# A change to a kernel

A Trainium2 kernel in Tile. Each change is traced through the code before it is run; then its result is given, and at the end why.

## The inputs

From the reference program:

~~~python
D_MODEL = 1024
BATCH = 1
SEQ = 512
DEPTH = 1
PLE_DIM = 256
N_ATT_HEADS = 8
ATT_HEAD_DIM = 64
ATT_WIDTH = N_ATT_HEADS * ATT_HEAD_DIM
KV_RANK = 128
N_IDX_HEADS = 8
IDX_HEAD_DIM = 64
TOPK_MAX = 256
Q_BLOCK = 128
D_CONV = 512
CONV_GROUPS = 8
CONV_K = 3
D_FF = 2816
FFN_CONV_K = 3
N_BRANCHES = 2
LN_EPS = 1e-5
DEEPNORM_ALPHA = (2.0 * DEPTH) ** 0.25
DEEPNORM_BETA = (8.0 * DEPTH) ** -0.25
IN_SPLITS = (ATT_WIDTH, KV_RANK, N_IDX_HEADS * IDX_HEAD_DIM, IDX_HEAD_DIM, N_IDX_HEADS,
             D_CONV, D_CONV, D_CONV, D_MODEL, D_MODEL)
IN_WIDTH = sum(IN_SPLITS)
kernel_name = "hybrid_dsa_shortconv_convffn_deepnorm_ple"
_drawn_inputs = setup_inputs
def setup_inputs(seed: int = 0) -> dict:
    key = jax.random.key(seed)
    ks = iter(jax.random.split(key, 40))
    f32 = jnp.float32
    def nrm(shape, scale):
        return jax.random.normal(next(ks), shape, f32) * scale
    def gain(shape):
        return 1.0 + 0.02 * jax.random.normal(next(ks), shape, f32)
    def bias(shape):
        return 0.02 * jax.random.normal(next(ks), shape, f32)
    L = DEPTH
    beta = DEEPNORM_BETA
    return {
        "x": jax.random.normal(next(ks), (BATCH, SEQ, D_MODEL), f32),
        "p": jax.random.normal(next(ks), (DEPTH, BATCH, SEQ, PLE_DIM), f32),
        "ln_emb_g": gain((D_MODEL,)),
        "ln_emb_b": bias((D_MODEL,)),
        "w_in": nrm((L, D_MODEL, IN_WIDTH), D_MODEL ** -0.5),
        "b_gate": bias((L, N_BRANCHES, D_MODEL)),
        "kv_norm_g": gain((L, KV_RANK)),
        "w_uk": nrm((L, N_ATT_HEADS, KV_RANK, ATT_HEAD_DIM), KV_RANK ** -0.5),
        "w_uv": nrm((L, N_ATT_HEADS, KV_RANK, ATT_HEAD_DIM), KV_RANK ** -0.5 * beta),
        "k_idx_ln_g": gain((L, IDX_HEAD_DIM)),
        "k_idx_ln_b": bias((L, IDX_HEAD_DIM)),
        "mix_conv_w": nrm((L, CONV_K, D_CONV), CONV_K ** -0.5),
        "mix_conv_b": bias((L, D_CONV)),
        "w_br_att": nrm((L, ATT_WIDTH, D_MODEL), ATT_WIDTH ** -0.5 * beta),
        "w_br_conv": nrm((L, D_CONV, D_MODEL), D_CONV ** -0.5 * beta),
        "w_o": nrm((L, D_MODEL, D_MODEL), D_MODEL ** -0.5 * beta),
        "ln1_g": gain((L, D_MODEL)),
        "ln1_b": bias((L, D_MODEL)),
        "w_ffn_up": nrm((L, D_MODEL, 2 * D_FF), D_MODEL ** -0.5),
        "ffn_conv_w": nrm((L, FFN_CONV_K, 2 * D_FF), FFN_CONV_K ** -0.5),
        "ffn_conv_b": bias((L, 2 * D_FF)),
        "w_ffn_down": nrm((L, D_FF, D_MODEL), D_FF ** -0.5 * beta),
        "w_ple_gate": nrm((L, D_MODEL, D_MODEL), D_MODEL ** -0.5),
        "b_ple_gate": bias((L, D_MODEL)),
        "w_ple": nrm((L, PLE_DIM, D_MODEL), PLE_DIM ** -0.5 * beta),
        "ln2_g": gain((L, D_MODEL)),
        "ln2_b": bias((L, D_MODEL)),
    }
def setup_inputs(seed=0):
    import zlib
    import numpy as np
    out = dict(_drawn_inputs(seed))
    spreads = {}
    factors = {'ln_emb_g': 2.675,
     'ln_emb_b': 2.842,
     'b_gate': 8.0,
     'kv_norm_g': 8.0,
     'w_uk': 3.701,
     'w_uv': 2.835,
     'k_idx_ln_g': 8.0,
     'k_idx_ln_b': 8.0,
     'mix_conv_b': 38.811,
     'w_br_att': 2.845,
     'ln1_g': 2.821,
     'ln1_b': 2.809,
     'ffn_conv_b': 7.129,
     'b_ple_gate': 64.0,
     'ln2_g': 7.835,
     'ln2_b': 7.848}
    for name, (base, spread) in spreads.items():
        noise = np.random.default_rng([zlib.crc32(name.encode()), seed]).standard_normal(out[name].shape)
        drawn = base * np.exp(spread * noise) if base else spread * noise
        out[name] = jnp.asarray(drawn.astype(out[name].dtype))
    for name, factor in factors.items():
        out[name] = (out[name] * factor).astype(out[name].dtype)
    return out
~~~

## The kernel

This version passes the check below. Parts that the changes do not touch are left out, as marked.

~~~python
from contextlib import ExitStack
import concourse.bass as bass
import concourse.tile as tile
from concourse import mybir
from concourse._compat import with_exitstack
from concourse.masks import make_identity
F32 = mybir.dt.float32
F32R = mybir.dt.float32r
AF = mybir.ActivationFunctionType
OP = mybir.AluOpType
P = 128
S = 512
D = 1024
NB = S // P
# ... lines 15 to 31 left out
class Chunk:
    def __init__(self, k, src, resident=False, lo="v", after=0, cols=1024, lead=None):
        self.k, self.src, self.resident, self.lo_eng, self.after = k, src, resident, lo, after
        self.cols = slice(*cols) if isinstance(cols, tuple) else slice(0, cols)
        self.lead = k.LEAD if lead is None else lead
# ... lines 37 to 39 left out
    def dma(self):
        self.raw = self.k.wpool.tile([P, 1024], F32, name=f"wr{self.n}", tag="wr", bufs=self.k.RAW)
        self.k.nc.sync.dma_start(self.raw[:, self.cols], self.src[:, self.cols])
    def split(self):
        k, nc = self.k, self.k.nc
        if self.resident:
            self.hi = k.k4(f"wh{self.n}", F32R)
            self.lo = k.k4(f"wl{self.n}", F32R)
        else:
            self.hi = k.wpool.tile([P, 1024], F32R, name=f"wh{self.n}", tag="wh", bufs=k.WHL)
            self.lo = k.wpool.tile([P, 1024], F32R, name=f"wl{self.n}", tag="wl", bufs=k.WHL)
        hi, lo, raw = (t[:, self.cols] for t in (self.hi, self.lo, self.raw))
        nc.scalar.copy(hi, raw)
        k.low(self.lo_eng, lo, raw, hi)
class Kern:
    RAW = 4
    WHL = 4
    LEAD = 3
    NK4 = 28
    SIDE_NS = 3600
    SUM_AT = 30
    ATT_AT = (-2, 0, 2, 4, 6, 7, 8, 10, 12, 13, 14)
    def __init__(self, ctx, tc, a, out):
        self.ctx, self.tc, self.nc, self.a, self.out = ctx, tc, tc.nc, a, out
        self._n = 0
        self.wpool = ctx.enter_context(tc.tile_pool(name="wpool", bufs=1))
# ... lines 66 to 70 left out
    def counter(self):
        self._n += 1
        return self._n
    def k4(self, name, dt=F32, shape=(P, 1024)):
        return self.main.tile(list(shape), dt, name=name, tag="k4", bufs=self.NK4)
# ... lines 76 to 82 stand in the diff
            t = self.ps("xT")
# ... lines 84 to 95 stand in the diff
        return self.psum.tile([P, 512], F32, name=f"{name}_{self.counter()}", tag="ps", bufs=8)
    def sm(self, name, shape, dt=F32, bufs=1):
        return self.small.tile(list(shape), dt, name=f"{name}_{self.counter()}", tag=name, bufs=bufs)
    def low(self, eng, lo, raw, hi):
        (self.nc.vector if eng == "v" else self.nc.gpsimd).tensor_tensor(lo, raw, hi.bitcast(F32), op=OP.subtract)
    def evac_split(self, hi, lo, src):
        self.nc.scalar.copy(hi, src)
        self.nc.vector.tensor_tensor(lo, src, hi.bitcast(F32), op=OP.subtract)
    def evac_split_by_pool(self, name, hi, lo, src):
        t = self.k2(name)
        self.nc.scalar.copy(t, src)
        self.nc.scalar.copy(hi, src)
        self.nc.gpsimd.tensor_tensor(lo, t, hi.bitcast(F32), op=OP.subtract)
# ... lines 109 to 113 left out
    def mm3_pair(self, heads, qs, n):
        for qp, kp in ((0, 0), (0, 1), (1, 0)):
            for o, q, k, half in heads:
                rows = slice(half * 64, half * 64 + 64)
                self.nc.tensor.matmul(o, q[rows, qp, qs], k[rows, kp, :n], start=qp + kp == 0, stop=qp == 1)
        return [x[0] for x in heads]
    def rstd(self, var):
        nc = self.nc
        v = self.sm("veps", [P, 1], bufs=4)
        nc.vector.tensor_scalar(v, var, EPS, None, op0=OP.add)
# ... lines 124 to 129 left out
    def ln_stats(self, z, st=None, halves=(0, 1)):
        nc = self.nc
        if st is None:
# ... lines 133 to 136 left out
    def ln_aggr(self, st):
# ... lines 138 to 142 left out
        nc.vector.tensor_scalar(nm, mv[:, 0:1], -1.0, None, op0=OP.mult)
        nmr = self.sm("nmr", [P, 1], bufs=4)
        nc.gpsimd.tensor_tensor(nmr, nm, r, op=OP.mult)
        return mv, r, nmr
# ... lines 147 to 153 left out
    def setup(self):
        nc, a = self.nc, self.a
        self.xb = [self.k4(f"x{b}") for b in range(NB)]
        self.pT = self.k4("pT", F32, (P, 2, S))
        self.wple = self.k4("wple", F32, (P, 2, 512))
        self.wx_raw = [self.k4(f"wxr{i}", F32, (P, 4, 200)) for i in range(2)]
# ... lines 160 to 168 left out
        for b in range(2, NB):
# ... lines 170 to 177 left out
        self.tri = self.k4("tri", F32, (P, S))
# ... lines 179 to 185 left out
        for b in range(1, NB):
            self.madd[b] = self.sm(f"madd{b}", [P, (b + 1) * P])
    def start(self):
# ... lines 189 to 229 left out
        def low(g, q):
            hi, lo = (self.hTt[q][:, :, i, 256 * g:256 * g + 256] for i in range(2))
            nc.vector.tensor_tensor(lo, hx[g, q], hi.bitcast(F32), op=OP.subtract)
        def ple(b):
            o = self.ps("ple")
            tb = slice(b * P, (b + 1) * P)
# ... lines 236 to 246 left out
        def small_proj(b, between=None):
            o = self.ps("ckv")[:, :400]
            tb = slice(b * P, (b + 1) * P)
# ... lines 250 to 262 left out
        def small_norm(bs):
# ... lines 264 to 281 left out
            def rest():
                for i, b in enumerate(bs):
# ... lines 284 to 287 left out
                    for k in range(2):
                        nc.vector.scalar_tensor_tensor(kn[:, k], kn[:, 2], r[:, 1, i:i + 1], self.kib,
                                                       op0=OP.mult, op1=OP.add)
                    cn = self.sm("cn", [P, R], bufs=4)
                    nc.vector.scalar_tensor_tensor(cn, o[:, :R], r[:, 0, i:i + 1], self.kvg, op0=OP.mult, op1=OP.mult)
                    nc.scalar.copy(self.ckn[:, 0, b], cn)
# ... lines 294 to 296 left out
        def small_T(b):
# ... lines 298 to 300 left out
            tb = slice(b * P, (b + 1) * P)
            nc.tensor.transpose(self.ck_ps[:, tb], cn, self.ident)
            nc.tensor.transpose(self.ki_ps[:, tb], kn[:, :2].rearrange("p a d -> p (a d)"), self.ident)
# ... lines 304 to 329 left out
        self.advance(0, 1)
# ... lines 331 to 337 left out
        self.advance(0, 2)
# ... lines 339 to 353 left out
        self.advance(0, 4)
# ... lines 355 to 358 left out
        self.advance(0, 5)
        rest()
        for b in range(NB):
# ... lines 362 to 364 left out
        def finish():
            self.ckT = self.k4("ckT", F32R, (P, 2, S))
            self.kiT = self.k4("kiT", F32R, (P, 2, S))
            for b in range(NB):
                small_T(b)
            self.evac_split(self.kiT[:, 0], self.kiT[:, 1], self.ki_ps)
            self.evac_split(self.ckT[:, 0], self.ckT[:, 1], self.ck_ps)
        self.small_keys = finish
    def fm(self, chunk, n=slice(0, S), nm="fm", o=None):
        o = self.ps(nm)[:, :n.stop - n.start] if o is None else o
        w = [t.rearrange("p (k m) -> p k m", k=KC) for t in (chunk.hi, chunk.lo)]
        for c in range(KC):
            self.mm3(o, w[0][:, c], w[1][:, c], self.hT[c][:, 0, n], self.hT[c][:, 1, n],
                     c == 0, c == KC - 1)
        return o
    def plan(self):
        nc, a = self.nc, self.a
# ... lines 382 to 387 stand in the diff
            self.chunks.append(c)
            return c
        def step(fn, ws=()):
            i = len(self.steps)
            for w in ws:
                if w.need is None:
                    w.need = i
                w.last = i
            self.steps.append(fn)
        def wa(i, **kw):
            return chunk(a["w_a"][i], **kw)
        self.qiT, self.qaT = [], []
        LATE = slice(P, S)
        def qidx(j, w):
            def f():
                o = self.fm(w, LATE, "qi")
                t = self.k4(f"qi{j}", F32R, (P, 2, S - P))
                self.evac_split(t[:, 0], t[:, 1], o)
                self.qiT.append(t)
            return f
        def qatt(j, w):
            def f():
                o = self.fm(w, nm="qa")
                t = self.k4(f"qa{j}", F32R, (P, 2, S))
                self.evac_split_by_pool(f"qac{j}", t[:, 0], t[:, 1], o)
                self.qaT.append(t)
            return f
        self.first_half = []
        def in_halves(fn, w):
            ab = [slice(0, 256), slice(256, S)]
# ... lines 418 to 423 left out
            self.first_half.append(first)
            return second
        self.score = {}
        def scores(b, heads):
            SB = (b + 1) * P
            if b not in self.score:
                self.score[b] = self.k4(f"score{b}", F32, (P, SB))
            sc = self.score[b]
            os = self.mm3_pair([(self.ps("raw")[:, :SB], self.qiT[h // 2], self.kiT, h % 2) for h in heads],
                               slice((b - 1) * P, b * P), SB)
            for h, o in zip(heads, os):
                rl = self.k2(f"rl{b}_{h}")[:, :SB]
                nc.scalar.activation(rl, o, AF.Relu, scale=SCALE)
                prev = self.tri[:, S - SB:] if h == 0 else sc
                nc.vector.scalar_tensor_tensor(sc, rl, self.widx[b][:, h:h + 1], prev,
                                               op0=OP.mult, op1=OP.add)
        def topk(b):
# ... lines 441 to 450 left out
            nc.vector.tensor_scalar(self.madd[b], cur, LIMIT, DROP, op0=OP.is_ge, op1=OP.mult)
            self.ready.add(b)
            yield SB
        def topks():
            for b in range(1, NB):
# ... lines 456 to 460 left out
        def uk_prep():
            raw = self.k2("wuk_raw")
            nc.scalar.dma_start(raw, a["w_uk"])
            self.wuk = self.k4("wuk", F32R, (P, 2, 512))
            nc.scalar.copy(self.wuk[:, 0], raw)
            nc.gpsimd.tensor_tensor(self.wuk[:, 1], raw, self.wuk[:, 0].bitcast(F32), op=OP.subtract)
        def kproj():
            for j in range(4):
                o = self.ps("kT")
                js = slice(j * P, (j + 1) * P)
                self.mm3(o, self.wuk[:, 0, js], self.wuk[:, 1, js], self.ckT[:, 0], self.ckT[:, 1], True, True)
                t = self.k4(f"kT{j}", F32R, (P, 2, S))
                self.evac_split(t[:, 0], t[:, 1], o)
                self.kT.append(t)
        self.olat = {}
        self.attT = []
        def att_a(g, b):
            SB = (b + 1) * P
            qs = slice(b * P, (b + 1) * P)
# ... lines 480 to 512 left out
        def att_c(g, b, pTs):
# ... lines 514 to 518 left out
            tb = slice(b * P, (b + 1) * P)
# ... lines 520 to 536 left out
            def f():
                if n - 3 in (3, 7):
                    att_d((n - 3) // 4)
                if 0 <= n - 2 < len(seq):
                    g, b = seq[n - 2]
                    att_c(g, b, self.att_state.pop(("b", n - 2)))
                if 0 <= n - 1 < len(seq):
                    g, b = seq[n - 1]
                    self.att_state["b", n - 1] = att_b(g, b, self.att_state.pop(("a", n - 1)))
                if 0 <= n < len(seq):
                    g, b = seq[n]
                    while b not in self.ready:
                        next(self.side)
                    self.att_state["a", n] = att_a(g, b)
# ... lines 551 to 553 left out
        def conv_sb(dst, src, wcol, bcol, tap):
# ... lines 555 to 558 left out
            nc.vector.scalar_tensor_tensor(dst[:, 2:], src[:, :S - 2], v[:, wcol:wcol + 1], dst[:, 2:],
                                           op0=OP.mult, op1=OP.add)
        def conv_mix(dst, src, j):
            v = self.vec
            w = [v[:, NV_MW + j + 4 * i:NV_MW + j + 4 * i + 1] for i in range(3)]
            nc.scalar.activation(dst, src, AF.Identity, bias=v[:, NV_MB + j:NV_MB + j + 1], scale=w[2])
            for i in (1, 0):
# ... lines 566 to 568 left out
                nc.gpsimd.tensor_tensor(dst[:, 2 - i:], dst[:, 2 - i:], t[:, :n], op=OP.add)
        def cvc(o, j):
            t = self.k2(f"cvc{j}")
            nc.scalar.copy(t, o)
            self.cv["c"] = t
        def cvx(o, j):
            u = self.k2(f"cvu{j}")
            nc.vector.tensor_tensor(u, o, self.cv["c"], op=OP.mult)
# ... lines 577 to 579 left out
        def cvb(o, j):
            y = self.k2(f"cvy{j}")
            nc.vector.tensor_tensor(y, o, self.cv["t"], op=OP.mult)
            d = self.k4(f"cvT{j}", F32R, (P, 2, S))
            nc.scalar.copy(d[:, 0], y)
            nc.gpsimd.tensor_tensor(d[:, 1], y, d[:, 0].bitcast(F32), op=OP.subtract)
            self.cvT.append(d)
        fns = dict(c=cvc, x=cvx, b=cvb)
        def conv(kind, j, w):
            def f():
                fns[kind](self.fm(w, nm="cv"), j)
# ... lines 591 to 593 left out
        def gate(j, which, w):
            def f():
                o = self.fm(w, nm="gt")
                if which == 0:
                    self.gs[j] = [None, o]
                    return
                pa, pc = self.gs[j][1], o
                if j < 2:
                    s = [self.k2(f"sig{j}{i}") for i in range(2)]
                else:
                    t = self.k4(f"sig{j}", F32, (P, 2, S))
                    s = [t[:, 0], t[:, 1]]
                for i, src in ((0, pa), (1, pc)):
                    col = NV_GATE + 8 * i + j
                    nc.scalar.activation(s[i], src, AF.Sigmoid, bias=self.vec[:, col:col + 1])
                self.gs[j] = s
            return f
        def branch(jj, which, w):
            src = (self.attT, self.cvT)[which]
            def f():
                wh, wl = (t.rearrange("p (j k m) -> p j k m", j=2, k=4) for t in (w.hi, w.lo))
                for i in range(2):
                    j = 2 * jj + i
                    s = self.gs[j]
                    o = self.ps("br")
                    for c in range(4):
                        self.mm3(o, wh[:, i, c], wl[:, i, c], src[c][:, 0], src[c][:, 1], c == 0, c == 3)
                    nc.vector.tensor_tensor(s[which], o, s[which], op=OP.mult)
                    if which == 0:
                        nc.vector.tensor_tensor(s[0], s[0], s[1], op=OP.add)
                        d = self.k4(f"mT{j}", F32R, (P, 2, S))
                        nc.scalar.copy(d[:, 0], s[0])
                        nc.gpsimd.tensor_tensor(d[:, 1], s[0], d[:, 0].bitcast(F32), op=OP.subtract)
                        self.mT.append(d)
                        del self.gs[j]
            return f
        def tok_mm(o, w, kk, act, b, start, stop, n=slice(0, 512)):
            tb = slice(b * P, (b + 1) * P)
            wh, wl = (t.rearrange("p (k n) -> p k n", k=2)[:, kk, n] for t in (w.hi, w.lo))
            nc.tensor.matmul(o, act[:, 0, tb], wh, start=start, stop=False)
            nc.tensor.matmul(o, act[:, 0, tb], wl, start=False, stop=False)
            nc.tensor.matmul(o, act[:, 1, tb], wh, start=False, stop=stop)
        def wb(i, **kw):
            return chunk(a["w_b"][i], **kw)
        def and_scores(j, fn):
            def f():
                fn()
                if j < 0:
                    self.small_keys()
                    return
                for b in (3, 2, 1):
                    scores(b, range(2 * j, 2 * j + 2))
            return f
        early = [(wa(8 + i, lo="pv"[i], resident=True), kind) for i, kind in enumerate("cx")]
        for w, kind in early:
            w.second = in_halves(lambda o, kind=kind: fns[kind](o, 0), w)
        for j in range(4):
            fn = qidx(j, w := wa(j))
            step(and_scores(j - 2, fn) if j else fn, [w])
        for i, (w, kind) in enumerate(early):
# ... lines 654 to 661 stand in the diff
            def f():
                fn()
                kproj()
            return f
        at_first = len(self.steps)
        order = [("b", 0)] + [("q", j) for j in range(4)] + [(kind, j) for j in range(1, 4) for kind in "cxb"]
        att_at = {len(order) + at: n for n, at in enumerate(self.ATT_AT)}
        order += [("g", 0, 0), ("g", 0, 1), ("g", 1, 0), ("g", 1, 1), ("r", 0, 1),
                  ("g", 2, 0), ("g", 2, 1), ("g", 3, 0), ("g", 3, 1), ("r", 1, 1), ("g", 4, 0), ("g", 4, 1),
                  ("g", 5, 0), ("g", 5, 1), ("r", 2, 1), ("r", 0, 0), ("r", 1, 0), ("r", 2, 0)]
# ... lines 672 to 681 stand in the diff
                fn = qatt(o[1], w)
            else:
                w = wa(8 + 3 * o[1] + "cxb".index(o[0]), lo="p")
                fn = conv(*o, w)
# ... lines 686 to 688 left out
            n = att_at.get(i)
            if n is not None:
                fn = with_att(n, fn)
            if n == 4:
                uv = chunk(a["w_uv"], resident=True)
                ws.append(uv)
            step(fn, ws)
# ... lines 696 to 702 stand in the diff
            self.bcast("ln_emb_g", D, ge)
            self.bcast("ln_emb_b", D, be)
            for t in (ge, be):
                nc.scalar.mul(t, t, ALPHA)
            for b in range(NB):
                t = self.k4(f"hr{b}")
                nc.sync.dma_start(t, self.hdram[b])
                nc.gpsimd.tensor_tensor(t, t, ge, op=OP.mult)
                nc.gpsimd.tensor_tensor(t, t, be, op=OP.add)
                self.hr.append(t)
        def ln1_load():
            self.g1, self.b1 = self.k4("g1"), self.k4("b1")
            self.bcast("ln1_g", D, self.g1)
            self.bcast("ln1_b", D, self.b1)
        self.preps.setdefault(at_first + max(att_at) + 2, []).append(res_load)
        self.acc = {}
        def wo_half0(kk, w):
            def f():
                if kk == 0:
                    ln1_load()
                    for b in range(NB):
                        self.acc[b] = self.ps("wo")
                for i in range(2):
                    for b in range(NB):
                        tok_mm(self.acc[b], w, i, self.mT[2 * kk + i], b, kk == 0 and i == 0, kk == 3 and i == 1)
                if kk == 3:
                    self.st1 = {}
                    for b in range(NB):
                        z = self.hr[b]
                        nc.vector.tensor_tensor(z[:, :512], self.acc[b], z[:, :512], op=OP.add)
                        self.st1[b] = self.ln_stats(z, halves=(0,))
            return f
        def ln1(b):
            z = self.hr[b]
            mv, r, nmr = self.ln_aggr(self.st1[b])
            nc.vector.scalar_tensor_tensor(z, z, mv[:, 0:1], self.g1, op0=OP.subtract, op1=OP.mult)
            nc.vector.scalar_tensor_tensor(z, z, r, self.b1, op0=OP.mult, op1=OP.add)
            self.h1.append(z)
# ... lines 741 to 747 stand in the diff
                for kk in range(4):
                    for i in range(2):
                        tok_mm(o, ws[kk], i, self.mT[2 * kk + i], b, kk == 0 and i == 0, kk == 3 and i == 1)
                z = self.hr[b]
                nc.vector.tensor_tensor(z[:, 512:], o, z[:, 512:], op=OP.add)
                self.ln_stats(z, self.st1[b], halves=(1,))
                ln1(b)
                if b >= 1:
                    ln1_T(b - 1)
            return f
        for kk in range(4):
            w = wb(kk)
            step(wo_half0(kk, w), [w])
        ws = [wb(4 + kk, resident=kk > 1, lo="p" if kk > 1 else "v") for kk in range(4)]
        for b in range(NB):
            step(wo_half1(b, ws), ws)
        def ple1(pc, w):
            def f():
                self.pw = [[self.k4(f"pw{h}{i}", F32, (P, 2, 512)) for i in range(2)] for h in range(2)]
                for i in range(2):
                    nc.sync.dma_start(self.pw[0][i], self.pwdram[i].rearrange("p (b n) -> p b n", b=2))
                act = [[t.rearrange("p (k t) -> p k t", k=2)[:, k] for t in (pc.hi, pc.lo)] for k in range(2)]
                for b in range(NB):
                    tb = slice(b * P, (b + 1) * P)
                    o = self.ps("ple")
                    for k in range(2):
                        wh, wl = (t.rearrange("p (k n) -> p k n", k=2)[:, k] for t in (w.hi, w.lo))
                        self.mm3(o, act[k][0][:, tb], act[k][1][:, tb], wh, wl, k == 0, k == 1)
                    nc.scalar.copy(self.pw[1][b // 2][:, b % 2], o)
            return f
        pc, w = chunk(a["p_T"]), wb(9)
        step(ple1(pc, w), [pc, w])
        at_ple = len(self.steps)
        def ple_gate(half, b, ws):
            def f():
                if half == 0 and b == 0:
                    self.bpg = self.k4("bpg")
                    self.bcast("b_ple_gate", D, self.bpg)
                o = self.ps("pg")
                for kk in range(4):
                    for i in range(2):
                        tok_mm(o, ws[kk], i, self.hT[2 * kk + i], b, kk == 0 and i == 0, kk == 3 and i == 1)
                rest = gated(half, b, o)
                if b == 0:
                    ln1_T(3)
                rest()
            return f
        def gated(half, b, o):
            hs = slice(half * 512, half * 512 + 512)
            s = self.k2(f"pg{half}{b}")
            nc.vector.tensor_tensor(s, o, self.bpg[:, hs], op=OP.add)
            nc.scalar.activation(s, s, AF.Sigmoid)
            pw = self.pw[half][b // 2][:, b % 2]
            nc.gpsimd.tensor_tensor(pw, s, pw, op=OP.mult)
            h = self.h1[b][:, hs]
            return lambda: nc.vector.scalar_tensor_tensor(h, h, ALPHA, pw, op0=OP.mult, op1=OP.add)
        def ple_gate1(kk, w):
            def f():
                if kk == 0:
                    self.acc = {b: self.ps("pg") for b in range(NB)}
                for b in range(NB):
                    for i in range(2):
                        tok_mm(self.acc[b], w, i, self.hT[2 * kk + i], b, kk == 0 and i == 0, kk == 3 and i == 1)
                if kk == 3:
                    for r in [gated(1, b, self.acc[b]) for b in range(NB)]:
                        r()
            return f
        ws = [wb(10 + kk, resident=True, lo="p") for kk in range(4)]
        for b in range(NB):
            step(ple_gate(0, b, ws), ws)
        for kk in range(4):
            w = wb(14 + kk)
            step(ple_gate1(kk, w), [w])
# ... lines 821 to 824 left out
        def slot(tiles, i, name, dt=F32):
            if i % 4 == 0:
                tiles.append(self.k4(f"{name}{i // 4}", dt, (P, 4, 256)))
            return tiles[i // 4][:, i % 4]
        def conv_up(j, which, o):
# ... lines 830 to 832 left out
            if which == 0:
                self.ff[j] = t
                self.later.append(lambda: nc.scalar.activation(t, t, AF.Silu))
            else:
                self.later.append(lambda: parts(j, self.ff.pop(j), t))
        def do_later():
# ... lines 839 to 841 left out
        def parts(j, g, t):
# ... lines 843 to 848 left out
            v.tensor_tensor(first, g[:, :256], t[:, :256], op=OP.mult)
            v.tensor_tensor(second, g[:, 256:], t[:, 256:], op=OP.mult)
            if late:
                v.tensor_tensor(p["T2"], p["T1"], second, op=OP.subtract)
                v.tensor_tensor(p["T3"], second, p["T3"], op=OP.subtract)
                nc.gpsimd.tensor_tensor(p["T4"], p["T2"], first, op=OP.add)
            else:
                hi, lo = (slot(x, i, n, F32R) for x, n in zip(self.split["B11"], ("B11h", "B11l")))
                nc.scalar.copy(hi, first)
                nc.gpsimd.tensor_tensor(p["T1"], second, first, op=OP.subtract)
                v.tensor_tensor(lo, first, hi.bitcast(F32), op=OP.subtract)
        def ffn(j, which, w):
            def f():
                o = self.fm(w, nm="ff")
                do_later()
                conv_up(j, which, o)
# ... lines 865 to 871 left out
            def f():
                if i == 0:
                    nc.sync.dma_start(wsum[j][0][:, :512], u[:, :512])
                    nc.sync.dma_start(wsum[j][0][:, 512:], g[:, :512])
                else:
                    nc.sync.dma_start(wsum[j][1][:, :512], g[:, 512:])
                    nc.sync.dma_start(wsum[j][1][:, 512:], g[:, :512])
            return f
        def weight_add(j, i):
            u, (s0, s1) = a["w_a"][37 + 2 * j], wsum[j]
# ... lines 882 to 887 stand in the diff
                t, x, y, minus = ((b11, b11, b12, False), (b12, b22, b12, False),
                                  (b22, b11, b22, True), (b21, b22, b21, True))[n]
                if minus:
                    nc.vector.scalar_tensor_tensor(t, x, -1.0, y, op0=OP.mult, op1=OP.subtract)
                else:
                    nc.vector.tensor_tensor(t, x, y, op=OP.subtract)
            return f
        def row_parts(n):
            def f():
                b = self.hblock[((0, 0), (0, 1), (1, 1), (1, 0))[n]]
                hi, lo = (self.k4(f"hs{x}{n}", F32R, (P, 4, 256)) for x in "hl")
                nc.scalar.copy(hi, b)
                nc.vector.tensor_tensor(lo, b, hi.bitcast(F32), op=OP.subtract)
                self.hsum[n] = [(hi[:, c], lo[:, c]) for c in range(4)]
            return f
        self.hsum = {}
        def block_mm(o, w, at, rows, start, stop):
            wh, wl = (t.rearrange("p (k m) -> p k m", k=KC)[:, 4 * at:4 * at + 4] for t in (w.hi, w.lo))
# ... lines 906 to 910 left out
        def by_blocks(j, n, w):
            def rows(g, h):
                return [(self.hT[4 * g + c][:, 0, 256 * h:256 * h + 256], self.hT[4 * g + c][:, 1, 256 * h:256 * h + 256])
                        for c in range(4)]
            def f():
                if n == 0:
                    self.blocks[j] = [self.ps("ffb")[:, :256] for _ in range(3)] + [self.k2(f"c{i}{j}") for i in range(2)]
                x, y, z, cg, cu = self.blocks[j]
                A, B = slice(0, 256), slice(256, 512)
                if n == 0:
                    block_mm(x, w, 0, rows(0, 0), True, False)
                    nc.scalar.copy(cg[:, A], x)
                    block_mm(y, w, 1, rows(1, 0), True, True)
                    nc.vector.tensor_tensor(cg[:, A], cg[:, A], y, op=OP.add)
                elif n == 1:
                    block_mm(z, w, 0, self.hsum[0], True, False)
                    nc.scalar.mul(cu[:, B], z, -1.0)
                    block_mm(x, w, 1, self.hsum[2], False, False)
                    nc.scalar.copy(cg[:, B], x)
                    do_later()
                elif n == 2:
                    block_mm(z, w, 0, rows(1, 1), False, True)
                    nc.vector.tensor_tensor(cg[:, B], cg[:, B], z, op=OP.add)
                    block_mm(x, w, 1, self.hsum[1], False, False)
                    nc.vector.tensor_tensor(cu[:, B], cu[:, B], x, op=OP.subtract)
                    conv_up(j, 0, cg)
                else:
                    block_mm(x, w, 1, self.hsum[3], False, True)
                    nc.scalar.mul(cu[:, A], x, -1.0)
                    del self.blocks[j]
                    conv_up(j, 1, cu)
            return f
# ... lines 943 to 949 left out
                "abcd": lambda i: sd["acd"][i]}
        def sum_copy(n, i):
            return lambda: nc.sync.dma_start(sd[n][i], wd[base[n], i])
        def sum_add(n, i):
# ... lines 954 to 982 stand in the diff
        TAILC = 4
        PRODUCTS = ((wd[0], "B11", "X"), (wd[1], "B21", "Y"), (sd["acd"], "T2", "X"), (wd[3], "T4", "W"),
                    (sd["ac"], "T3", "X"), (sd["cd"], "T1", "Z"), (sd["abcd"], "B22", "V"))
        self.banks, self.mv2 = {}, {}
        F0, F1 = slice(0, 512), slice(512, 1024)
        def take_part(name, q):
            n = 4 if q < 2 else HALF - 8
            if name in ("B21", "T1"):
# ... lines 991 to 993 left out
                hi, lo = (t[:, 4 * q:4 * q + 4] for t in self.in_hT)
            else:
                hi, lo = (self.k4(f"{name}{x}{q}", F32R, (P, 4, 256)) for x in "hl")
            for t, ts in zip((hi, lo), self.split.setdefault(name, ([], []))):
                ts.append(t)
            raw = self.part[name][q]
            nc.scalar.copy(hi[:, :n], raw[:, :n])
            self.low("v", lo[:, :n], raw[:, :n], hi[:, :n])
        def load_last():
            self.st2 = {b: self.sm("st2", [P, 4, 6], bufs=4)[:, :4 if b == NB - 1 else 2] for b in range(NB)}
            self.g2, self.b2 = ([self.k2(f"{n}{h}") for h in range(2)] for n in ("g2", "b2"))
            for n, ts in (("ln2_g", self.g2), ("ln2_b", self.b2)):
# ... lines 1006 to 1011 left out
        def product_mm(o, c, n, kk, w, blk):
            name, bank = PRODUCTS[n][1:]
            hi, lo = self.split[name]
            wh, wl = (t.rearrange("p (k n) -> p k n", k=2) for t in (w.hi, w.lo))
            tb = slice(blk * P, blk * P + P)
            for i in range(min(2, HALF - 2 * kk)):
                k = 2 * kk + i
                ah, al = (t[k // 4][:, k % 4, tb] for t in (hi, lo))
# ... lines 1020 to 1023 left out
        def add_to(b, fs, o, op=OP.add):
            z = self.h1[b][:, fs]
            if op is OP.add:
                nc.vector.tensor_tensor(z, o, z, op=OP.add)
            else:
                nc.vector.tensor_tensor(z, z, o, op=op)
        def part_stats(b, fs):
            w = 256 if b == NB - 1 else 512
            for i in range(fs.start // w, fs.stop // w):
                nc.vector.bn_stats(self.st2[b][:, i], self.h1[b][:, i * w:i * w + w])
        def after_product(n):
            o = [x[0] for x in self.banks[PRODUCTS[n][2]]]
            for i in range(2):
                e, l = i, 2 + i
                if n in (0, 1):
                    add_to(e, F0, o[i])
                    if n == 1:
                        part_stats(e, F0)
                elif n == 2:
                    add_to(l, F0, o[i])
                elif n == 3:
                    add_to(e, F1, o[i])
                elif n == 4:
                    add_to(e, F1, o[i], OP.subtract)
                    part_stats(e, F1)
                    self.mv2[e] = mean_rstd(self.st2[e])
                    add_to(l, F1, o[i], OP.subtract)
        def finish_late(blk):
            o, b = self.banks["Z"][blk][0], 2 + blk
            add_to(b, F1, o)
            part_stats(b, F1)
            add_to(b, F0, o, OP.subtract)
        def product(n, kk, w):
            def f():
                if n == 0 and kk == 0:
                    load_last()
                bank = PRODUCTS[n][2]
                if kk == 0 and n not in (2, 4):
                    self.banks[bank] = [[self.ps("dn")[:, :c[1] - c[0]] for c in cuts(n, blk)] for blk in range(2)]
                for blk in range(2):
                    for o, c in zip(self.banks[bank][blk], cuts(n, blk)):
                        product_mm(o, slice(*c), n, kk, w, blk)
                if kk == NCH - 1 and n < 5:
                    after_product(n)
                if n == 5 and kk in (1, 3):
                    last_norm(kk // 2)
                if n == 6:
                    finish_late(kk)
            return f
        def mean_rstd(st):
            mv = self.sm("mv", [P, 2], bufs=4)
# ... lines 1075 to 1094 stand in the diff
                for q, (_, be) in qs:
                    nc.vector.scalar_tensor_tensor(z[:, q], z[:, q], r, be, op0=OP.mult, op1=OP.add)
                nc.sync.dma_start(rows[:, 512:], z[:, 512:])
                (nc.sync if b < 2 else nc.scalar).dma_start(rows[:, :512], z[:, :512])
            if b == NB - 2:
                self.pending.append(rest)
            else:
                rest()
        def tail(blk, ws):
            b = 2 + blk
            def f():
                for o, c in zip(self.banks["V"][blk], cuts(6, blk)):
                    for n, w in enumerate(ws):
                        product_mm(o, slice(*c), 6, NCH - TAILC + n, w, blk)
                    add_to(b, slice(*c), o)
                    part_stats(b, slice(*c))
                    if self.pending:
                        self.pending.pop()()
                last_norm(b)
            return f
        self.pending = []
        for i, (name, q) in enumerate((p[1], q) for p in PRODUCTS[1:] for q in range(3)):
            self.preps.setdefault(len(self.steps) + 8 * i // 5, []).append(lambda x=name, q=q: take_part(x, q))
        for n, (src, name, bank) in enumerate(PRODUCTS):
            for kk in range(NCH if n < 6 else NCH - TAILC):
                w = chunk(src[kk], cols=1024 if kk < NCH - 1 else 512)
                step(product(n, kk, w), [w])
        ws = [chunk(sd["abcd"][kk], resident=kk > 3, cols=1024 if kk < NCH - 1 else 512) for kk in range(NCH - TAILC, NCH)]
        for blk in range(2):
            step(tail(blk, ws), ws)
        self.preps.setdefault(5, []).append(uk_prep)
# ... lines 1126 to 1129 left out
    def advance(self, i, most=10 ** 9):
        ch = self.chunks
        def load():
            while self.nd < len(ch) and self.nd < self.ns + self.RAW:
                ch[self.nd].dma()
                self.nd += 1
        load()
        while self.ns < min(len(ch), most) and ch[self.ns].due <= i:
            c = ch[self.ns]
            if not c.resident and sum(not x.resident and x.last >= i for x in ch[:self.ns]) >= self.WHL:
                break
            c.split()
            self.ns += 1
# ... lines 1143 to 1149 stand in the diff
            if self.side_from is not None and i >= self.side_from:
                left = self.SIDE_NS
                while left > 0:
                    c = next(self.side, None)
                    if c is None:
                        self.side_from = None
                        break
                    left -= c
# ... lines 1158 to 1160 left out
def _layout(inputs):
# ... lines 1162 to 1172 left out
    wa = [col(q_idx, j) for j in range(4)] + [col(q_att, j) for j in range(4)]
    for j in range(4):
        wa += [col(cv_c, j), col(cv_x, j), col(cv_b, j)]
    for j in range(8):
        wa += [col(g_att, j), col(g_conv, j)]
    for j in range(NF):
        wa += [col(up[:, :DFF], j), col(up[:, DFF:], j)]
# ... lines 1180 to 1204 left out
    return {
        "x": g["x"][0], "p_T": rows(np.ascontiguousarray(g["p"][0, 0].T)).reshape(P, -1),
        "w_a": np.stack(wa), "w_b": np.stack(wb), "w_br": np.stack(br), "w_dn": down,
# ... lines 1208 to 1233 left out
~~~

## The check

Each version is built for the chip and then run in the instruction-level simulator with its race detector on. The run must end, and the outputs must be finite and agree with the reference within bounds. A version can fail by a data race, a semaphore race, a deadlock, NaN or inf, wrong values, a read of memory that it has not written, or a refusal by the build. The simulator fills memory that was never written with NaN and refuses most reads of bytes that still belong to an earlier tile. Tile gives a tile its slot at its first write; tiles of one tag take their slots in the order in which the code first writes them, while other ready work may be reordered; a deadlock over slots is found when the kernel is built.

## Change 1, to the kernel above

~~~diff
--- before.py
+++ after.py
@@ -76,7 +76,7 @@
     def new_hT(self, name):
         self.hTt = [self.main.tile([P, 4, 2, S], F32R, name=f"{name}{i}", tag="hT", bufs=2) for i in range(2)]
         self.hT = [self.hTt[c // 4][:, c % 4] for c in range(KC)]
-    def put_T(self, b, h, keep=None):
+    def put_T(self, b, h):
         nc = self.nc
         tb = slice(b * P, (b + 1) * P)
         for g in range(2):
@@ -84,12 +84,8 @@
             for i in range(4):
                 c = 4 * g + i
                 nc.tensor.transpose(t[:, i * P:(i + 1) * P], h[:, c * P:(c + 1) * P], self.ident)
-            t4 = t.rearrange("p (c t) -> p c t", c=4)
-            self.evac_split(self.hTt[g][:, :, 0, tb], self.hTt[g][:, :, 1, tb], t4)
-            if keep is not None:
-                if b % 2 == 0:
-                    keep[g, b // 2] = self.k4(f"hr{g}{b // 2}", F32, (P, 4, 256))
-                nc.scalar.copy(keep[g, b // 2][:, :, b % 2 * P:b % 2 * P + P], t4)
+            self.evac_split(self.hTt[g][:, :, 0, tb], self.hTt[g][:, :, 1, tb],
+                            t.rearrange("p (c t) -> p c t", c=4))
     def k2(self, name, dt=F32, shape=(P, 512)):
         return self.main.tile(list(shape), dt, name=name, tag="k2", bufs=8)
     def ps(self, name):
@@ -382,6 +378,7 @@
         self.steps = []
         self.chunks = []
         self.preps = {}
+        self.own_advance = set()
         self.nd = self.ns = 0
         def chunk(src, **kw):
             c = Chunk(self, src, **kw)
@@ -654,8 +651,11 @@
             step(and_scores(2 + i, w.second), [w])
             w.need = 0
         def with_att(n, fn):
+            i = len(self.steps)
+            self.own_advance.add(i)
             def f():
                 att_step(n)()
+                self.advance(i)
                 fn()
             return f
         def and_keys(fn):
@@ -672,10 +672,10 @@
         order += [("g", j, i) for j in (6, 7) for i in range(2)] + [("r", 3, 1), ("r", 3, 0)]
         for i, o in enumerate(order):
             if o[0] == "g":
-                w = wa(20 + 2 * o[1] + o[2], lo="p" if i <= max(att_at) else "v")
+                w = wa(20 + 2 * o[1] + o[2], lo="p" if i < 16 else "v")
                 fn = gate(o[1], o[2], w)
             elif o[0] == "r":
-                w = chunk(a["w_br"][2 * o[1] + o[2]], lo="p" if i <= max(att_at) else "v")
+                w = chunk(a["w_br"][2 * o[1] + o[2]], lo="p" if i < 16 else "v")
                 fn = branch(o[1], o[2], w)
             elif o[0] == "q":
                 w = wa(4 + o[1], lo="v" if o[1] == 1 else "p")
@@ -696,7 +696,6 @@
         uv.last = at_first + max(att_at)
         self.side_from = at_first - 1
         self.h1 = []
-        self.hblock = {}
         def res_load():
             self.hr = []
             ge, be = self.k4("ge"), self.k4("be")
@@ -741,7 +740,7 @@
         def ln1_T(b):
             if b == 0:
                 self.new_hT("h1T")
-            self.put_T(b, self.h1[b], self.hblock)
+            self.put_T(b, self.h1[b])
         def wo_half1(b, ws):
             def f():
                 o = self.ps("wo1")
@@ -882,6 +881,13 @@
             to, what = ((s0[:, :512], u[:, 512:]), (s0[:, 512:], s0[:, :512]),
                         (s1[:, :512], s0[:, 512:]), (s1[:, 512:], u[:, :512]))[i]
             return lambda: nc.gpsimd.dma_start(to, what, accum_op=OP.add, max_dma_last_dim=4096)
+        self.hblock = {}
+        def row_block(g, h):
+            def f():
+                t = self.hblock[g, h] = self.k4(f"hb{g}{h}", F32, (P, 4, 256))
+                hi, lo = (self.hTt[g][:, :, i, 256 * h:256 * h + 256].bitcast(F32) for i in range(2))
+                nc.vector.tensor_tensor(t, hi, lo, op=OP.add)
+            return f
         def row_sums(n):
             def f():
                 b11, b12, b21, b22 = (self.hblock[g, h] for g in range(2) for h in range(2))
@@ -954,29 +960,33 @@
             return lambda: nc.gpsimd.dma_start(sd[n][i], adds[n](i), accum_op=OP.add, max_dma_last_dim=4096)
         at_ff = len(self.steps)
         for n in range(4):
-            self.preps.setdefault(at_ff - 7 + n // 2, []).append(row_sums(n))
+            self.preps.setdefault(at_ff - 7 + n // 2, []).append(row_block(n // 2, n % 2))
+            self.preps.setdefault(at_ff - 5 + n // 2, []).append(row_sums(n))
             self.preps.setdefault(at_ff - 4 + n, []).append(row_parts((0, 2, 1, 3)[n]))
-        late_step, when = None, []
+        when, left = [], []
+        def last_block():
+            for j in left:
+                w = wa(37 + 2 * j, cols=(512, 1024))
+                step(by_blocks(j, 3, w), [w])
+            left.clear()
         for j in range(NF):
             if j in BY_BLOCKS:
                 ws = [wa(36 + 2 * j)] + [chunk(t) for t in wsum[j]]
                 for n, w in enumerate(ws):
                     step(by_blocks(j, n, w), [w])
-                late_step = j
+                    if n == 0:
+                        last_block()
+                left.append(j)
                 continue
             for which in (0, 1):
                 when.append(len(self.steps))
                 w = wa(36 + 2 * j + which)
                 step(ffn(j, which, w), [w])
-                if late_step is not None:
-                    w = wa(37 + 2 * late_step, cols=(512, 1024))
-                    step(by_blocks(late_step, 3, w), [w])
-                    late_step = None
-        self.preps.setdefault(len(self.steps), []).append(do_later)
+                last_block()
         for n, (j, i) in enumerate((j, i) for i in range(2) for j in BY_BLOCKS):
             self.preps.setdefault(at_first + n, []).append(weight_copy(j, i))
         for n, (j, i) in enumerate((j, i) for i in (0, 3, 1, 2) for j in BY_BLOCKS):
-            self.preps.setdefault(at_first + 8 + n, []).append(weight_add(j, i))
+            self.preps.setdefault(at_first + 8 + 3 * n // 4, []).append(weight_add(j, i))
         for n, (name, i) in enumerate(copies):
             self.preps.setdefault(at_first + self.SUM_AT + n, []).append(sum_copy(name, i))
             self.preps.setdefault(when[n], []).append(sum_add(name, i))
@@ -1075,20 +1085,18 @@
             nc.vector.bn_aggr(mv, st)
             return mv, self.rstd(mv[:, 1:2])
         def last_norm(b):
-            by_pool = (0, 0, 448, 0)[b]
+            by_pool = b == NB - 2
             z, st = self.h1[b], self.st2[b]
             rows = self.out[b * P:(b + 1) * P, :]
-            gb = [[t[q.start // 512][:, q.start % 512:][:, :q.stop - q.start] for t in (self.g2, self.b2)]
-                  for q in (slice(0, by_pool), F1, slice(by_pool, 512))]
+            gb = [[t[h] for t in (self.g2, self.b2)] for h in range(2)]
             if by_pool:
                 mv, r, nmr = self.ln_aggr(st)
-                q = slice(0, by_pool)
-                nc.scalar.activation(z[:, q], z[:, q], AF.Identity, bias=nmr, scale=r)
-                nc.gpsimd.tensor_tensor(z[:, q], z[:, q], gb[0][0], op=OP.mult)
-                nc.gpsimd.tensor_tensor(z[:, q], z[:, q], gb[0][1], op=OP.add)
+                nc.scalar.activation(z[:, F0], z[:, F0], AF.Identity, bias=nmr, scale=r)
+                nc.gpsimd.tensor_tensor(z[:, F0], z[:, F0], gb[0][0], op=OP.mult)
+                nc.gpsimd.tensor_tensor(z[:, F0], z[:, F0], gb[0][1], op=OP.add)
             else:
                 mv, r = self.mv2.pop(b) if b in self.mv2 else mean_rstd(st)
-            qs = list(zip([F1, slice(by_pool, 512)], gb[1:]))
+            qs = [(F1, gb[1])] + ([] if by_pool else [(F0, gb[0])])
             for q, (g, _) in qs:
                 nc.vector.scalar_tensor_tensor(z[:, q], z[:, q], mv[:, 0:1], g, op0=OP.subtract, op1=OP.mult)
             def rest():
@@ -1143,7 +1151,8 @@
             load()
     def run(self):
         for i, fn in enumerate(self.steps):
-            self.advance(i)
+            if i not in self.own_advance:
+                self.advance(i)
             for f in self.preps.get(i, ()):
                 f()
             fn()
~~~

### Trace

**Step 1. The hunks, in order.**
1. `put_T` loses its `keep` argument.
2. `put_T` loses the ScalarE copy of the PSUM view `t4` into four `k4` tiles `hr{g}{b//2}`. `evac_split` stays.
3. New set `own_advance`.
4. `with_att` records its step index and calls `self.advance(i)` between `att_step(n)()` and `fn()`. This moves first writes of tags `wr`, `wh` and `wl`.
5. The `lo` engine of gate and branch chunks turns from GpSimd to VectorE at `i < 16`.
6. `self.hblock = {}` is removed.
7. `ln1_T` calls `put_T` without `keep`.
8. New `row_block(g, h)`: a `k4` tile `hb{g}{h}` [128, 4, 256] = hi + lo of `hTt[g]`.
9. Schedule of `row_block`, `row_sums`, `row_parts`; new `last_block`; the `do_later` prep after the FFN loop is deleted; `weight_add` goes to `at_first + 8 + 3*n//4`.
10. `last_norm`: the GpSimd share of block 2 grows from 448 columns to `F0`.
11. `run` skips `advance(i)` for steps in `own_advance`.

**Step 2. `put_T` (hunks 1, 2, 6, 7).** The rearranged view is the old `t4`, with ScalarE and VectorE reading PSUM as before. One reader of each `ps` tile goes, so its release comes earlier and no explicit wait goes with it. `self.hblock` is now bound in `plan` before any closure runs.

**Step 3. Who writes what `row_block` reads?** Counting back from `at_ff`: `ple_gate1` is `at_ff-4..-1`, `ple_gate(0,b)` is `at_ff-8..-5`, `ple1` is `at_ff-9`, `wo_half1` is `at_ff-13..-10`. `ln1_T(0..2)` run in `wo_half1` b=1..3, and `ln1_T(3)` runs in `ple_gate` under `if b == 0`, step `at_ff-8`. The first `row_block` prep is at `at_ff-7`, so all 512 token columns of `h1T` are written. Both inputs are SBUF from partition 0, shape [128, 4, 256], bitcast to F32, and the output is F32. `lo` was formed as `src - hi`, so hi + lo returns the old value up to the rounding of `lo`.

**Step 4. Prep order of the row work.** `run` executes preps before the step, in append order.
- `at_ff-7`: blocks (0,0), (0,1). `at_ff-6`: blocks (1,0), (1,1).
- `at_ff-5`: `row_sums(0)` b11 = b11 - b12, `row_sums(1)` b12 = b22 - b12.
- `at_ff-4`: appended by n=0 `row_parts(0)`, then by n=2, 3 `row_sums(2)` b22 = -b11 - b22 and `row_sums(3)` b21 = -b22 - b21.
- `at_ff-3`: `row_parts(2)` reads (1,1); `at_ff-2`: `row_parts(1)` reads (0,1); `at_ff-1`: `row_parts(3)` reads (1,0).

`row_parts(0)` reads (0,0) = b11, final since `at_ff-5`; `row_sums(2)` only reads it. Each part follows its sum, and the sums keep the order 0, 1, 2, 3. The values are unchanged.

**Step 5. Slots of `k4` (28).** The four block tiles are first written at `at_ff-7/-6` instead of `at_ff-12..-8`, and die in the preps of the same steps as before. Their lifetime shrinks, so the peak count cannot rise from this hunk.

**Step 6. `advance` inside attention steps (hunks 3, 4, 11).** `i = len(self.steps)` is taken just before `step(fn, ws)`, so it equals the index `run` uses. `len(order)` is 1 + 4 + 9 = 14 when `att_at` is built, giving order indices 12, 14, 16, 18, 20, 21, 22, 24, 26, 27, 28. `fn()` still follows `advance(i)`, so its chunk is split first. Does `att_step` need a chunk split by the skipped call? Only `uv`, with need at order index 20 (n=4). `if n - 3 in (3, 7): att_d(...)` first fires at n=6, index 22, after `advance` at 20. `att_c` runs from n=2, before `uv` is needed in the old code too. The move places `split` copies behind the attention work on ScalarE. A `wh` slot is taken only when fewer than `WHL` earlier chunks have `x.last >= i`, so its previous readers are traced earlier. That guard is untouched, and no cycle forms.

**Step 7. `lo` engine (hunk 5).** Order indices 16..28 now run `tensor_tensor(lo, raw, hi.bitcast(F32))` on VectorE. All operands are SBUF, and indices above 28 already took `"v"`. Its producers, the DMA and the ScalarE copy, are traced before it.

**Step 8. `weight_add` timing.** Let m be the size of `BY_BLOCKS`; its definition is left out. Copies run at offsets 0..2m-1. Add n runs at 8 + 3n//4, which is monotone, so the chain i = 0, 3, 1, 2 per j keeps its order: add 1 reads `s0[:, :512]` after add 0, add 2 reads `s0[:, 512:]` after add 1. Must a copy precede its add? Add 3 writes `s1[:, 512:]`, at n = m + k, offset 8 + 3(m+k)//4; the copy of `s1` sits at m + k. With x = m + k ≤ 2m - 1, 8 + 3x//4 ≥ x holds up to x = 32, and on a tie the copy was appended first. NF = 2816/128 = 22, so only m ≥ 17 could break it. The old loop emitted block 3 only after a plain `ffn` step, so each blocked j had a plain j behind it and m ≤ 11. The Trainium skill, "DMA: Bandwidth & Descriptors", says queue order does not order dependent or accumulating DMAs; here the order comes from Tile's dependencies in trace order, which is preserved.

**Step 9. `last_block`.** For an isolated blocked j, `left` is empty at n=0, j is appended, and `last_block()` fires after `ffn(j+1, 0)`; the call after `which = 1` finds `left` empty. This is the old sequence, with the same `when` entries. By step 8 no blocked j is last or adjacent to another, so `left` ends empty.

**Step 10. The deleted `do_later` prep.** `ffn` does `o = self.fm(...)`, `do_later()`, `conv_up(j, which, o)`. `conv_up` with `which == 1` only queues `lambda: parts(j, self.ff.pop(j), t)`. The last FFN step is `ffn(21, 1)`: it drains the queue, then queues `parts(21)`. The printed callers of `do_later` were `ffn`, `by_blocks` at n=1, and the deleted prep. None runs after `ffn(21, 1)` now, so `parts(21)` is never traced. The diff adds no substitute. `copies` and lines 991 to 993 are left out and are not counted on.

**Step 11. Who reads the missing part?** HALF is 11 by `n = 4 if q < 2 else HALF - 8` and NF = 22. j=21 is the last late index, 10, in tile q=2 at position 2. That tile comes from `slot` at index 8, so it exists, with positions 0 and 1 written. `take_part(name, 2)` does `nc.scalar.copy(hi[:, :n], raw[:, :n])` with n = 3, reading position 2. `parts(21)` would have written `first`, `second`, T2 and T4 there. `B21` at q=2 is the third prep, offset 8·2//5 = 3. Those bytes hold an earlier tile's data, since `k4` slots have rotated many times. The simulator refuses that read before a wrong value can reach the output.

**Step 12. `last_norm` (hunk 10).** For b=2, `F0` goes through ScalarE and GpSimd with `gb[0]` = `g2[0]`, `b2[0]`, 512 wide, all SBUF; `qs` holds `F1` only. For other b, `qs` covers `F1` and `F0` on VectorE. Every column is normalised once before the two stores.

**Step 13. Weighing.** Steps 2 to 9 and 12 close. Steps 10 and 11 give a fault on every schedule: the last gated product is never formed, and `take_part` reads its unwritten position. The build sees an allocated tile and has no evident cause to refuse. The forecast is a refused read of bytes of an earlier tile, with NaN or wrong values as the lesser alternatives.

Verdict before the run: it reads memory that it has not written, or goes out of bounds (chance of passing: 14 in 100).

### Result

The version read memory that it had not written, or went out of bounds.

~~~text
RuntimeError: Attempt to read data for sbuf tensor B212_5924 (id: 815) accessed memory that's potentially conflicting with
  - hsl1_3844 (line 75, id: 564)
~~~

## Trying a fix

Steps 10 and 11 found it. `B212_5924`, id 815, is B21's tile at q=2; `hsl1_3844`, line 75 (`k4`), id 564, is the `row_parts(1)` tile formerly in its slot. Restoring the deleted `do_later` prep writes every missing part at once, ahead of `take_part`.

~~~diff
--- before.py
+++ after.py
@@ -984,4 +984,5 @@
                 step(ffn(j, which, w), [w])
                 last_block()
+        self.preps.setdefault(len(self.steps), []).append(do_later)
         for n, (j, i) in enumerate((j, i) for i in range(2) for j in BY_BLOCKS):
             self.preps.setdefault(at_first + n, []).append(weight_copy(j, i))
~~~

The prep stands at the first product step and is appended before the `take_part` preps, so the queued `parts(21)` writes position 2 before `B21` at q=2 reads it three steps later. It opens no new `k4` slot tile, since index 10 joins a tile begun at index 8. The risk is a second fault, in the moved `advance` calls or the earlier `weight_add` DMAs, that the early stop hid; a pass is likelier. Chance of passing: 80 in 100.

The patched version passed the check.

The pass confirms that the missing drain caused the refusal and that no second fault lay behind it in the simulator; the patched version was not run on a chip. The patch cures the fault: `parts(21)` is traced ahead of its readers. Only the prep's deletion is given up. The forecast's "opens no new `k4` slot tile" rests on left-out lines, where `HALF` and the start of `parts` stand.

## Why change 1 failed

The rule comes from the code: work queued by `conv_up` is traced only when a later `do_later` runs. Before the change, the prep at the first `product` step was that call for the last FFN step and stood ahead of every `take_part`. A chip would be harmed too (not run): the code omits the last 128 gated FFN channels and feeds stale bytes to the down projection.

The trace in hindsight. The trace's forecast was right, and by the right cause. Steps 10 and 11 decided it and hold; the message also settled step 13's alternatives of NaN or wrong values: the stale bytes were refused first. One number in step 5 is false: the old block tiles were first written at `at_ff-12` and `at_ff-10`, under `if b % 2 == 0`, and the last copy of `put_T` into them fell at `at_ff-8`; the conclusion that their lifetime shrinks stands. Step 11 left `p["T3"]` out of the writes of `parts(21)`. Item 5 of step 1 has the bound the wrong way round: at `i < 16` the engine stays GpSimd, and it turns to VectorE at indices 16 to 28, as step 7 says.

Steps 8 and 9 rested on the left-out `BY_BLOCKS`; step 6 assumed from left-out lines that only `att_d` needs `uv`; step 10 took from left-out lines that `do_later` empties the queue; step 11 inferred HALF = 11 and that `parts` writes the `B21` tile in left-out lines. The patched version keeps all the other edits and passes, so in the simulator those edits together bring no fault, as steps 2 to 9 and 12 concluded.

To carry over. When a change removes or moves a call that drains a queue of deferred work, such as `do_later`, follow the last trip of the loop that fills the queue and find the call that runs its final entry before the first reader of its output.
